# Attention output projection: partial products for more row tiles while the attention tail drains, and an engine choice for the weight split

A Trainium2 kernel in Tile, reviewed for correctness before it was run.

## The reference

~~~python
import jax, jax.numpy as jnp
from jax import lax
import numpy as np
D_MODEL = 1024
BATCH = 1
SEQ = 1024
DEPTH = 2
N_MIXERS = 2
N_ATTN_LAYERS = (DEPTH + 1) // 2
N_HGRN_LAYERS = DEPTH // 2
ATTN_HEAD_DIM = 64
ATTN_HEADS = D_MODEL // ATTN_HEAD_DIM
DILATED_PATTERNS = ((128, 1), (512, 4), (2048, 16))
N_GROUPS = len(DILATED_PATTERNS)
ROPE_THETA = 10000.0
HGRN_EXPAND = 128
HGRN_HEADS = D_MODEL // HGRN_EXPAND
HGRN_DK = HGRN_EXPAND
HGRN_DV = D_MODEL // HGRN_HEADS
HGRN_CHUNK = 64
D_FF = 4 * D_MODEL
LN_EPS = 1e-5
RMS_EPS = 1e-6
DEEPNORM_ALPHA = (2 * DEPTH) ** 0.25
DEEPNORM_BETA = (8 * DEPTH) ** -0.25
kernel_name = 'hybrid_dilated_attn_hgrn2_deepnorm'
F32 = jnp.float32
def layer_norm(x, g, b):
    xf = x.astype(F32)
    mu = jnp.mean(xf, axis=-1, keepdims=True)
    var = jnp.mean(jnp.square(xf - mu), axis=-1, keepdims=True)
    return ((xf - mu) * lax.rsqrt(var + LN_EPS) * g.astype(F32) + b.astype(F32)).astype(x.dtype)
def rotary(x, pos):
    e = x.shape[-1]
    half = e // 2
    inv = ROPE_THETA ** (-jnp.arange(half, dtype=F32) * (2.0 / e))
    ang = pos.astype(F32)[:, None] * inv[None, :]
    cos = jnp.cos(ang)[None, :, None, :]
    sin = jnp.sin(ang)[None, :, None, :]
    xf = x.astype(F32)
    x1, x2 = xf[..., :half], xf[..., half:]
    return jnp.concatenate([x1 * cos - x2 * sin, x2 * cos + x1 * sin], axis=-1).astype(x.dtype)
def dilated_window_attention(q, k, v, window, dilation):
    B, S, H, E = q.shape
    blk = window // dilation
    span = dilation * blk
    s_pad = -(-S // span) * span
    n = s_pad // dilation
    nb = n // blk
    pad = ((0, 0), (0, s_pad - S), (0, 0), (0, 0))
    def to_blocks(t):
        t = jnp.pad(t, pad).reshape(B, n, dilation, H, E).transpose(0, 2, 1, 3, 4)
        return t.reshape(B * dilation, nb, blk, H, E)
    def with_prev(t):
        prev = jnp.pad(t, ((0, 0), (1, 0), (0, 0), (0, 0), (0, 0)))[:, :-1]
        return jnp.concatenate([prev, t], axis=2)
    qb, kb, vb = to_blocks(q), to_blocks(k), to_blocks(v)
    kk, vv = with_prev(kb), with_prev(vb)
    s = jnp.einsum('znqhe,znkhe->znhqk', qb, kk).astype(F32) * (E ** -0.5)
    qi = jnp.arange(blk)[:, None]
    kj = jnp.arange(2 * blk)[None, :]
    dist = qi + blk - kj
    in_band = (dist >= 0) & (dist <= blk)
    kabs = jnp.arange(nb)[:, None, None] * blk + kj[None] - blk
    valid = in_band[None] & (kabs >= 0)
    s = jnp.where(valid[None, :, None], s, -jnp.inf)
    m = jnp.max(s, axis=-1, keepdims=True)
    p = jnp.exp(s - m)
    l = jnp.sum(p, axis=-1, keepdims=True)
    o = jnp.einsum('znhqk,znkhe->znqhe', (p / l).astype(v.dtype), vv)
    lse = (m + jnp.log(l))[..., 0].transpose(0, 1, 3, 2)
    def from_blocks(t):
        t = t.reshape(B, dilation, n, *t.shape[3:]).swapaxes(1, 2)
        return t.reshape(B, s_pad, *t.shape[3:])[:, :S]
    return from_blocks(o), from_blocks(lse)
def dilated_attention_mixer(x, w_in, w_out):
    B, S, _ = x.shape
    proj = (x @ w_in).reshape(B, S, N_GROUPS, 3, ATTN_HEADS, ATTN_HEAD_DIM)
    pos = jnp.arange(S)
    outs, lses = [], []
    for g, (window, dilation) in enumerate(DILATED_PATTERNS):
        q = rotary(proj[:, :, g, 0], pos)
        k = rotary(proj[:, :, g, 1], pos)
        o, lse = dilated_window_attention(q, k, proj[:, :, g, 2], window, dilation)
        outs.append(o)
        lses.append(lse)
    wts = jax.nn.softmax(jnp.stack(lses, axis=0), axis=0)
    o = jnp.einsum('gbsh,gbshe->bshe', wts, jnp.stack(outs, axis=0).astype(F32))
    return o.reshape(B, S, ATTN_HEADS * ATTN_HEAD_DIM).astype(x.dtype) @ w_out
def forget_lower_bounds(lb_logits):
    c = jnp.cumsum(jax.nn.softmax(lb_logits.astype(F32), axis=0), axis=0)
    return c - c[0]
def hgrn2_mixer(x, w_in, w_out, norm_g, lb):
    B, S, _ = x.shape
    H, K, V, C = HGRN_HEADS, HGRN_DK, HGRN_DV, HGRN_CHUNK
    nc = S // C
    q_raw, f_raw, i_raw = jnp.split(x @ w_in, [H * K, 2 * H * K], axis=-1)
    z = f_raw.astype(F32)
    log_f = jnp.logaddexp(jnp.log(lb), jnp.log1p(-lb) + jax.nn.log_sigmoid(z))
    key = (1.0 - lb) * jax.nn.sigmoid(-z)
    q = jax.nn.silu(q_raw.astype(F32))
    v = i_raw.astype(F32)
    def chunks(t, d):
        return t.reshape(B, nc, C, H, d).transpose(0, 3, 1, 2, 4)
    q, key, log_f, v = chunks(q, K), chunks(key, K), chunks(log_f, K), chunks(v, V)
    b = jnp.cumsum(log_f, axis=3)
    q_dec = q * jnp.exp(b)
    k_dec = key * jnp.exp(-b)
    causal = jnp.tril(jnp.ones((C, C), dtype=bool))
    a = jnp.where(causal, jnp.einsum('bhcid,bhcjd->bhcij', q_dec, k_dec), 0.0)
    o_intra = jnp.einsum('bhcij,bhcje->bhcie', a, v)
    b_last = b[:, :, :, -1:, :]
    kv = jnp.einsum('bhcjd,bhcje->bhcde', key * jnp.exp(b_last - b), v)
    chunk_decay = jnp.exp(b_last[:, :, :, 0, :])
    def step(state, inp):
        dec, kv_c = inp
        return dec[..., None] * state + kv_c, state
    s0 = jnp.zeros((B, H, K, V), F32)
    _, states = lax.scan(step, s0, (jnp.moveaxis(chunk_decay, 2, 0), jnp.moveaxis(kv, 2, 0)))
    o_inter = jnp.einsum('bhcid,cbhde->bhcie', q_dec, states)
    o = (o_intra + o_inter).transpose(0, 2, 3, 1, 4).reshape(B, S, H, V)
    o = o * lax.rsqrt(jnp.mean(o * o, axis=-1, keepdims=True) + RMS_EPS) * norm_g.astype(F32).reshape(H, V)
    return o.reshape(B, S, H * V).astype(x.dtype) @ w_out
def squared_relu_mlp(x, w_up, w_down):
    return jnp.square(jax.nn.relu(x @ w_up)) @ w_down
def setup_inputs(seed: int = 0) -> dict:
    key = jax.random.key(seed)
    ks = jax.random.split(key, 13)
    d_attn_in = N_GROUPS * 3 * ATTN_HEADS * ATTN_HEAD_DIM
    d_attn_out = ATTN_HEADS * ATTN_HEAD_DIM
    d_hgrn_in = 2 * HGRN_HEADS * HGRN_DK + HGRN_HEADS * HGRN_DV
    d_hgrn_out = HGRN_HEADS * HGRN_DV
    nrm = lambda k, shape, scale: jax.random.normal(k, shape, F32) * scale
    return {
        'x': nrm(ks[0], (BATCH, SEQ, D_MODEL), 1.0),
        'attn_w_in': nrm(ks[1], (N_ATTN_LAYERS, D_MODEL, d_attn_in), D_MODEL ** -0.5),
        'attn_w_out': nrm(ks[2], (N_ATTN_LAYERS, d_attn_out, D_MODEL), d_attn_out ** -0.5 * DEEPNORM_BETA),
        'hgrn_w_in': nrm(ks[3], (N_HGRN_LAYERS, D_MODEL, d_hgrn_in), D_MODEL ** -0.5),
        'hgrn_w_out': nrm(ks[4], (N_HGRN_LAYERS, d_hgrn_out, D_MODEL), d_hgrn_out ** -0.5 * DEEPNORM_BETA),
        'hgrn_norm_g': 1.0 + nrm(ks[5], (N_HGRN_LAYERS, d_hgrn_out), 0.02),
        'lb_logits': nrm(ks[6], (DEPTH, HGRN_HEADS * HGRN_DK), 0.1),
        'ln_mix_g': 1.0 + nrm(ks[7], (DEPTH, D_MODEL), 0.02),
        'ln_mix_b': nrm(ks[8], (DEPTH, D_MODEL), 0.02),
        'ln_ffn_g': 1.0 + nrm(ks[9], (DEPTH, D_MODEL), 0.02),
        'ln_ffn_b': nrm(ks[10], (DEPTH, D_MODEL), 0.02),
        'ffn_w_up': nrm(ks[11], (DEPTH, D_MODEL, D_FF), D_MODEL ** -0.5),
        'ffn_w_down': nrm(ks[12], (DEPTH, D_FF, D_MODEL), D_FF ** -0.5 * DEEPNORM_BETA),
    }
def reference(x, attn_w_in, attn_w_out, hgrn_w_in, hgrn_w_out, hgrn_norm_g, lb_logits,
              ln_mix_g, ln_mix_b, ln_ffn_g, ln_ffn_b, ffn_w_up, ffn_w_down):
    lbs = forget_lower_bounds(lb_logits)
    for i in range(DEPTH):
        j = i // N_MIXERS
        if i % N_MIXERS == 0:
            y = dilated_attention_mixer(x, attn_w_in[j], attn_w_out[j])
        else:
            y = hgrn2_mixer(x, hgrn_w_in[j], hgrn_w_out[j], hgrn_norm_g[j], lbs[i])
        x = layer_norm(DEEPNORM_ALPHA * x + y, ln_mix_g[i], ln_mix_b[i])
        y = squared_relu_mlp(x, ffn_w_up[i], ffn_w_down[i])
        x = layer_norm(DEEPNORM_ALPHA * x + y, ln_ffn_g[i], ln_ffn_b[i])
    return x
_drawn_inputs = setup_inputs
def setup_inputs(seed=0):
    import zlib
    import numpy as np
    out = dict(_drawn_inputs(seed))
    spreads = {}
    factors = {'hgrn_norm_g': 60.239, 'lb_logits': 8.0}
    for name, (base, spread) in spreads.items():
        noise = np.random.default_rng([zlib.crc32(name.encode()), seed]).standard_normal(out[name].shape)
        drawn = base * np.exp(spread * noise) if base else spread * noise
        out[name] = __import__('jax').numpy.asarray(drawn.astype(out[name].dtype))
    for name, factor in factors.items():
        out[name] = (out[name] * factor).astype(out[name].dtype)
    return out
~~~

## The kernel before

This version passed the check below.

Parts that the change does not touch are left out, as marked.

~~~python
import math
from contextlib import ExitStack
import concourse.bass as bass
import concourse.tile as tile
from concourse import mybir
from concourse.masks import make_identity
from concourse._compat import with_exitstack
F32 = mybir.dt.float32
F32R = mybir.dt.float32r
U8 = mybir.dt.uint8
AF = mybir.ActivationFunctionType
ALU = mybir.AluOpType
AX = mybir.AxisListType
P = 128
D = 1024
S = 1024
NK = D // P
HD = 64
NPAIR = 8
DIL = (1, 4, 16)
GORD = (2, 1, 0)
NG = 3
FF = 4096
NFF = FF // P
ALPHA = 4 ** 0.25
LN_EPS = 1e-5
RMS_EPS = 1e-6
CH = 64
NCH = S // CH
NSLOT = 50
NPRE = 2
PREA = 3
SPILL = (6, 5)
NKA = (6, 6)
EARLY = (2, 0)
NAHEAD = 8
NSTAY = 4
LATE = 2
LATEH = 2
LOADH = 7
SPLITH = 4
LAG = 5
LOADUP = 6
SPLITUP = 3
HOLD = 5
LOADDN = 8
SPLITDN = 2
SPLIT3 = 4
SHIFT = 4
LOADW = 8
SPLITW = 5
UNIT0 = 3
RESIDENT = 2
LOADV = 10
COMBV = 7
SPLITV = 5
LOWV = 3
LEADT = 8
SIZES = (3, 3, 3, 3, 3, 3, 3, 3)
ROPES = {3: ((-5, -3, -3, -1, 1, 2), (2, 4, 4, 5, 7, 8), (9, 11, 11, 12, 14, 15)),
         2: ((-4, -2, -2, -1, 1, 2), (2, 4, 4, 5, 7, 8))}
OFFS = (4, 6, 7, 9, 10, 12)
STATS = (11, 12, 14)
MIX = (18, 19, 19, 21, 22, 23, 24, 24, 25, 25, 26, 26, 27, 27)
TAIL = (ROPES[3], OFFS, STATS, MIX)
TSTEP = 7
@with_exitstack
def trunk_kernel(
    ctx: ExitStack,
    tc: tile.TileContext,
    x: bass.AP,
    xT: bass.AP,
    w_attn: bass.AP,
    w_attn_v: bass.AP,
    w_attn_out: bass.AP,
    w_hgrn: bass.AP,
    w_hgrn_v: bass.AP,
    w_hgrn_out: bass.AP,
    hgrn_g: bass.AP,
    lb_logits: bass.AP,
    ln_mix_g: bass.AP,
    ln_mix_b: bass.AP,
    ln_ffn_g: bass.AP,
    ln_ffn_b: bass.AP,
    w_up: bass.AP,
    w_down: bass.AP,
    cos_t: bass.AP,
    sin_t: bass.AP,
    masks: bass.AP,
    cmask: bass.AP,
    smask: bass.AP,
    bsel: bass.AP,
    out: bass.AP,
):
    nc = tc.nc
    cp = ctx.enter_context(tc.tile_pool(name="cp", bufs=1))
    up = ctx.enter_context(tc.tile_pool(name="up", bufs=NSLOT))
    wp = ctx.enter_context(tc.tile_pool(name="wp", bufs=3))
    sp = ctx.enter_context(tc.tile_pool(name="sp", bufs=4))
    ps = ctx.enter_context(tc.tile_pool(name="ps", bufs=1, space=bass.MemoryType.PSUM))
    dp = ctx.enter_context(tc.tile_pool(name="dp", bufs=1, space=bass.MemoryType.DRAM))
    def U(name, dt=F32):
        return up.tile([P, 1024], dt, name=name, tag="u")
    def bank(tag, name):
        return ps.tile([P, 512], F32, name=name, tag=tag, bufs={"mm": 3, "s": 2, "pt": 2, "o": 1}[tag])
    def small(shape, name, bufs=4, dt=F32):
        return sp.tile(shape, dt, name=name, tag=name, bufs=bufs)
    act = nc.scalar.activation
    class in_order:
        def __init__(self, engines):
            self.engines = engines
        def __enter__(self):
            self.first = len(nc.cur_bb.bb.instructions)
        def __exit__(self, *_):
            before = {}
            for i in list(nc.cur_bb.bb.instructions)[self.first:]:
                if i.engine in self.engines:
                    if i.engine in before:
                        tc.add_manual_dep(i, before[i.engine], mybir.DependencyInfo(
                            mybir.DependencyClass.NoSync, mybir.DependencyReason.DATA), reason="in_order")
                    before[i.engine] = i.name
    nc.scalar.preload_act_table_set("natural_log_exp_and_others")
    ident = cp.tile([P, P], F32, name="ident")
    make_identity(nc, ident)
    eps_ln = cp.tile([P, 1], F32, name="eps_ln")
    nc.gpsimd.memset(eps_ln, LN_EPS)
    eps_rms = cp.tile([P, 1], F32, name="eps_rms")
    nc.gpsimd.memset(eps_rms, RMS_EPS)
    one = cp.tile([P, 1], F32, name="one")
    nc.gpsimd.memset(one, 1.0)
    def split(raw, hi, lo):
        act(hi, raw, AF.Copy)
        nc.vector.tensor_sub(lo, raw, hi.bitcast(F32))
    def w_load(ap, name):
        raw = U(name + "r")
        nc.sync.dma_start(raw, ap)
        hi = U(name + "h", F32R)
        lo = U(name + "l", F32R)
        split(raw, hi, lo)
        return hi, lo
    class XT:
        def __init__(self, name):
            self.hi = [U(name + "h", F32R) for _ in range(NK // 2)]
            self.lo = [U(name + "l", F32R) for _ in range(NK // 2)]
        def h(self, k, c=slice(0, 512)):
            return self.hi[k // 2][:, (k % 2) * 512 + c.start:(k % 2) * 512 + c.stop]
        def l(self, k, c=slice(0, 512)):
            return self.lo[k // 2][:, (k % 2) * 512 + c.start:(k % 2) * 512 + c.stop]
    def new_xT(half, name):
        return XT(name)
    def proj(w, xs):
# ... lines 152 to 158 left out
        return o
    def rows(ps_t, a, w, t, dm, ks, start, stop):
        n = len(ks)
        for i, k in enumerate(ks):
            ah, al = a[k]
            wh, wl = w[k][:2]
            c = slice(dm * 512, dm * 512 + 512)
            nc.tensor.matmul(ps_t, ah(t), wh[:, c], start=start and i == 0, stop=False)
            nc.tensor.matmul(ps_t, ah(t), wl[:, c], start=False, stop=False)
# ... lines 168 to 172 left out
    def ln_math(z, gB, bB, store=None):
# ... lines 174 to 186 left out
        if store is not None:
# ... lines 188 to 191 left out
            return
        act(z, z, AF.Copy, scale=w[:, 3:4])
        nc.gpsimd.tensor_add(z, z, bB)
    def z_tr(z):
        out_ = []
# ... lines 197 to 203 left out
    def put(his, los, src, c, eng=None):
        src = src.rearrange("p (k c) -> p k c", c=P)
        for i in range(2):
            hi = his[i].rearrange("p (k c) -> p k c", c=512)[:, :, c]
            lo = los[i].rearrange("p (k c) -> p k c", c=512)[:, :, c]
            act(hi, src[:, 2 * i:2 * i + 2], AF.Copy)
            (eng or nc.vector).tensor_sub(lo, src[:, 2 * i:2 * i + 2], hi.bitcast(F32))
    def ln_tr(t, z, xs):
        x_ = xs[t // 4]
        c = slice((t % 4) * P, (t % 4) * P + P)
        for j, pt in enumerate(z_tr(z)):
            put(x_.hi[2 * j:2 * j + 2], x_.lo[2 * j:2 * j + 2], pt, c)
    class Fast:
        def __init__(self, name, all4=False):
# ... lines 218 to 231 left out
        def add(self, t, z):
            half, c = t // 4, slice((t % 4) * P, (t % 4) * P + P)
            first = not self.seen or self.seen[0] == half
            self.seen.append(half)
            v, g = nc.vector, nc.gpsimd
            p0, p1 = z_tr(z)
            def scratch(n):
                return wp.tile([P, 512], F32, name=f"fs{n}", tag="p" if n % 2 else "pts")
# ... lines 240 to 248 left out
            if first:
                a, b = ("11", "21") if half == 0 else ("12", "22")
                act(self.keep(a, t), p0, AF.Copy)
                act(self.keep(b, t), p1, AF.Copy)
                return
            t1, t2, t3, t4 = (scratch(n) for n in (1, 2, 3, 4))
            if half == 1:
                w12 = scratch(0)
                act(w12, p0, AF.Copy)
                v.tensor_sub(t3, p1, w12)
                g.tensor_sub(t1, w12, self.keep("11", t))
# ... lines 260 to 273 left out
    def parts_of(src, name):
        t = U(name, F32R)
        split(src, t[:, 0:512], t[:, 512:1024])
        return t
    def attention(pre, hc):
# ... lines 279 to 289 left out
        ORDA = (2, 1, 6, 7, 4, 5, 3)
        seq = [(gi, i, j) for gi in range(len(groups)) for i in ORDA for j in range(SIZES[gi])]
        L, R = slice(0, 512), slice(512, 1024)
# ... lines 293 to 295 left out
        NV = len(vp)
# ... lines 297 to 299 left out
        xtd = dp.tile([7, 2, P, 2048], F32, name="xtd")
# ... lines 301 to 306 left out
        def make_T(i):
            g = nc.gpsimd
            if i == 5:
                xr["T1"] = [U("xT1") for _ in range(2)]
# ... lines 311 to 324 left out
            hi = [U("xh", F32R) for _ in range(2)]
            lo = [U("xl", F32R) for _ in range(2)]
            made[i] = hi, lo
            if i in (1, 2):
                for q in range(2):
                    for c in (L, R):
                        split(src[q][:, c], hi[q][:, c], lo[q][:, c])
                        yield
                return
            for q in range(2):
                act(hi[q], src[q], AF.Copy)
            yield
            for q in range(2):
                nc.vector.tensor_sub(lo[q], src[q], hi[q].bitcast(F32))
                yield
        def keep_T(i):
            for n, part in enumerate(made[i]):
                for q in range(2):
                    nc.gpsimd.dma_start(xtd[i - 1, n][:, q * 1024:(q + 1) * 1024], part[q].bitcast(F32))
        def get_T(e, n):
            if e >= len(uses):
# ... lines 346 to 363 left out
        def split_w_(n):
# ... lines 365 to 380 left out
            t = H[n] = U("H", F32R)
            act(t[:, L], src, AF.Copy)
            lows[n] = src
        lows = {}
# ... lines 385 to 407 left out
        def split_v(u):
# ... lines 409 to 412 left out
            t = vH[u] = U("H", F32R)
            act(t[:, L], src, AF.Copy)
            vlows[u] = src
        def low_v(u):
# ... lines 417 to 419 left out
        def values(n, c):
# ... lines 421 to 426 left out
            bs = vbank[side]
            hi, lo = opT[n]
            rowwise = n >= NV - 2
            for q, k in ((c, x) for x in range(4)) if rowwise else ((x, c) for x in range(4)):
# ... lines 431 to 433 left out
                nc.tensor.matmul(o, hi[k // 2][:, xs], w[:, R], start=False, stop=False, skip_group_check=True)
                nc.tensor.matmul(o, lo[k // 2][:, xs], w[:, L], start=False, stop=end and k == 3, skip_group_check=True)
            for q in ((c,) if rowwise else range(4) if c == 3 else ()):
                name, new, add, done = {2: ("c11", 1, 0, 0), 1: ("c11", 0, 1, 1), 5: ("c22", 1, 0, 0), 6: ("c12", 1, 0, 0),
# ... lines 438 to 443 left out
                else:
                    act(d, bs[q], AF.Copy)
                if done:
                    t, ch = {"c11": (q, 0), "c12": (4 + q, 0), "c21": (q, 1), "c22": (4 + q, 1)}[name]
                    nc.gpsimd.dma_start(vda[g, 4 * ch:4 * ch + 4, t * P:(t + 1) * P, :].rearrange("r p c -> p r c"),
                                      d.rearrange("p (r c) -> p r c", c=P))
        def fetch_v(pr, g):
# ... lines 451 to 463 left out
        mask = cp.tile([P, 384], F32, name="mask")
        sel = cp.tile([P, NG * P], F32R, name="bsel")
        frow = U("frow", F32R)
        mdram = dp.tile([NPAIR, NG, 2, 2, S], F32, name="mdram")
# ... lines 468 to 471 left out
        def constants2():
            selw = wp.tile([P, 512], F32, name="selw", tag="p")[:, :NG * P]
            nc.sync.dma_start(selw, bsel)
            nc.gpsimd.tensor_copy(sel, selw)
            nc.gpsimd.memset(frow.bitcast(F32), 0.0)
        def cls(tl, g):
            d = DIL[g]
# ... lines 479 to 491 left out
        def pieces(pr, g, qT, kT, vn, og, sS):
# ... lines 493 to 495 left out
            def qk(b0):
# ... lines 497 to 506 left out
                for j in range(2):
# ... lines 508 to 511 left out
                    p = wp.tile([P, 2, 256], F32, name="p", tag="p")
# ... lines 513 to 520 left out
            def ptr(b):
# ... lines 522 to 528 left out
                pts = wp.tile([P, 512], F32, name="pts", tag="pts")
                act(pts[:, :2 * nb * P], pt[:, :2 * nb * P], AF.Copy)
                st["pt", b] = pts
            def pv(b):
# ... lines 533 to 544 left out
                if b % 4 == 3:
                    hb = b // 4
                    d = DIL[g]
                    if d == 1:
                        act(og[:, hb * 512:(hb + 1) * 512], o, AF.Copy)
                    else:
                        r = d // 2
                        act(og.rearrange("p (n r) -> p r n", r=d)[:, hb * r:(hb + 1) * r, :],
                            o.rearrange("p (r n) -> p r n", r=r), AF.Copy)
            return [
                [lambda: qk(0)],
# ... lines 556 to 561 left out
        def combine_tr(pr, g, sS, ml):
            pt = bank("pt", "mpt")
            nc.tensor.transpose(pt[:32, 0:P], sS.rearrange("p w a b -> p (w a b)"), ident)
            sr = small([32, P], "sr", 2)
            act(sr, pt[:32, 0:P], AF.Copy)
            yield
            md = mdram[pr, g]
# ... lines 569 to 580 left out
        def combine(pr, ml):
# ... lines 582 to 602 left out
            fh = wp.tile([P, 512], F32R, name="fh", tag="p")[:16, :NG * P].rearrange("p (g t) -> p g t", t=P)
            fl = wp.tile([P, 512], F32R, name="fl", tag="pts")[:16, :NG * P].rearrange("p (g t) -> p g t", t=P)
            act(fh, l, AF.Copy)
            yield
            v.tensor_sub(fl, l, fh.bitcast(F32))
            yield
            for g in range(NG):
                for i, f in enumerate((fh, fl)):
                    r = 4 * g + 2 * i
                    nc.sync.dma_start(frow[r:r + 2, :].bitcast(F32).rearrange("h (i t) -> h i t", t=P),
# ... lines 613 to 638 left out
        def product(n):
# ... lines 640 to 643 left out
            o, w = acc[j], H.pop(n)
            hi, lo = opT[tuse[n]]
            for k in range(4):
                wh, wl = w[:, k * P:(k + 1) * P], w[:, 512 + k * P:512 + (k + 1) * P]
                c = slice(k % 2 * 512, k % 2 * 512 + 512)
                nc.tensor.matmul(o, wh, hi[k // 2][:, c], start=begin and k == 0, stop=False, skip_group_check=True)
                nc.tensor.matmul(o, wh, lo[k // 2][:, c], start=False, stop=False, skip_group_check=True)
                nc.tensor.matmul(o, wl, hi[k // 2][:, c], start=False, stop=end and k == 3, skip_group_check=True)
            v = nc.vector
# ... lines 653 to 657 left out
            if i == 2:
                act(ex[:, L], o, AF.Copy)
            elif i == 1:
                v.tensor_add(ex[:, L], o, ex[:, L])
            elif i == 6:
                act(ex[:, R], o, AF.Copy)
            elif i == 7:
                act(ey[:, R], o, AF.Copy)
            elif i == 4:
                act(ey[:, L], o, AF.Copy)
            elif i == 5:
                v.tensor_add(ey[:, R], o, ey[:, R])
# ... lines 670 to 735 left out
            e = n + 1
            if e in building:
                next(building[e], None)
                if c == 3:
                    opT[e] = made[uses[e]]
            if c == 1 and uses[n] not in uses[:n] and uses[n] not in (2, 1)[:RESIDENT]:
                keep_T(uses[n])
            e = (u + LEADT) // 4
            if u % 4 == LEADT % 4 and e < NV and uses[e] in uses[:e]:
                get_T(e, 0)
                get_T(e, 1)
            for x in range(u + 4, 4 * NV):
                (g, i), k = vp[x // 4], x % 4
                if whens[x] - LOADV == u and g:
                    if i == 2:
                        load_v(g, 4 + k)
                    elif i == 1:
                        load_v(g, k)
            if u == 4 * NV - 8:
                constants()
            values(n, c)
            for x in range(4, 4 * NV):
                if max(whens[x] - LOWV, 0) == u and whens[x] >= LOWV:
                    low_v(x)
            for x in range(4, 4 * NV):
                if max(whens[x] - COMBV, 0) == u:
                    comb_v(x)
            for x in range(4, 4 * NV):
                if max(whens[x] - SPLITV, 0) == u:
                    split_v(x)
                    if whens[x] < LOWV:
                        low_v(x)
            m = u - (4 * NV - LOADW)
            if m >= 0:
                load_w(m)
            m = u - (4 * NV - SPLITW)
            if m >= 0:
                split_w_(m)
                if m >= 2:
                    low_w(m - 2)
        for e in (NV, NV + 1):
            for h in range(2):
                if e not in opT or opT[e] is not made.get(uses[e]):
                    get_T(e, h)
        for n in range(len(seq)):
            gi, i, j = seq[n]
            load_w(n + LOADW)
            if j == SIZES[gi] - 2:
                get_T(tuse[n] + 2, 0)
            if j == SIZES[gi] - 1:
                get_T(tuse[n] + 2, 1)
            if n == 18:
                constants2()
            if n == 36:
                hc.append(hgrn_consts())
            if n == len(seq) - 2 * PREA - 3:
                early = pre(oN)
            if n >= len(seq) - 2 * PREA - 1:
                next(early, None)
            product(n)
            for f in fill.pop(n, []):
                f()
            low_w(n + SPLITW - 2)
            split_w_(n + SPLITW)
            if i == 4 and j == SIZES[gi] - 1:
                base = n + 1 + 2 * SIZES[gi]
                work = [unit_work(gi, a, base) for a in range(SIZES[gi])]
                for a in range(SIZES[gi]):
                    adds, rope_of, core, stats, mix = work[a]
                    steps = [f for t in range(2) for f in (lambda rope_of=rope_of, t=t: rope_of(t),
                                                           lambda adds=adds, t=t: adds[t][0](),
                                                           lambda adds=adds, t=t: adds[t][1]())]
                    last = gi == len(groups) - 1
                    tb = TAIL if last else (ROPES[SIZES[gi]], OFFS, STATS, MIX)
                    for k, f in zip(tb[0][a], steps):
                        at(base + k, f)
                    for ks, fs in zip(tb[1:], (core, stats, mix)):
                        for k, f in zip(ks, fs):
                            at(base + (TSTEP if last else 7) * a + k, f)
        order.__exit__()
        lists = [fill.get(n, []) for n in range(len(seq), max(fill) + 1)]
        return oN, lists
    class Out:
        def __init__(self, w_dram, name, mixer):
            self.w_dram, self.name, self.mixer = w_dram, name, mixer
            self.w, self.raw, self.xo = {}, {}, [None, None]
        def load_w(self, k):
            raw = U("wor")
            self.w[k] = (U("woh", F32R), U("wol", F32R), raw)
            self.split_w(k, 0)
        def pre_steps(self, oN):
            for k in range(PREA):
                self.load(k, oN, 0)
                raw = U("wor")
                self.w[k] = (None, None, raw)
                nc.sync.dma_start(raw[:, :512], self.w_dram[k][:, :512])
            def steps():
                for k in range(PREA):
                    raw = self.w[k][2]
                    hi, lo = U("woh", F32R), U("wol", F32R)
                    self.w[k] = hi, lo, raw
                    split(raw[:, :512], hi[:, :512], lo[:, :512])
                    yield
                    self.split_k(k, 0)
                    yield
            return steps()
        def split_w(self, k, dm):
            hi, lo, raw = self.w[k]
            c = slice(dm * 512, dm * 512 + 512)
            nc.sync.dma_start(raw[:, c], self.w_dram[k][:, c])
            split(raw[:, c], hi[:, c], lo[:, c])
            if dm == 1:
                self.w[k] = (hi, lo)
        def load(self, k, oN, h):
            if k >= SPILL[self.mixer]:
                self.raw[k] = oN[k]
                return
            self.raw[k] = U("onr")
            c = slice(h * 512, h * 512 + 512)
            nc.sync.dma_start(self.raw[k][:, c], oN[k][:, c])
        def split_k(self, k, h):
            if self.xo[h] is None:
                self.xo[h] = new_xT(h, self.name + "o")
            split(self.raw[k][:, h * 512:(h + 1) * 512], self.xo[h].h(k), self.xo[h].l(k))
        def pre(self, oN):
            for k in range(NPRE):
                self.load(k, oN, 0)
                self.load_w(k)
            for k in range(NPRE):
                self.split_k(k, 0)
    def outproj_ln(pr, oN, fill, resid, gB_ap, bB_ap, keep):
        a = {}
        w = pr.w
        xo = pr.xo
        name = pr.name
        split_k = pr.split_k
        for k in range(NK):
            a[k] = (lambda t, k=k: xo[t // 4].h(k, slice((t % 4) * P, (t % 4) * P + P)),
                    lambda t, k=k: xo[t // 4].l(k, slice((t % 4) * P, (t % 4) * P + P)))
        nka = NKA[pr.mixer]
        for k in range((PREA, NPRE)[pr.mixer], nka):
            pr.load(k, oN, 0)
            pr.load_w(k)
            split_k(k, 0)
        for k in range(nka):
            pr.split_w(k, 1)
        z = []
        def load_z(t):
            while len(z) <= min(t, 7):
                zt = U("z")
                nc.sync.dma_start(zt, resid(len(z)))
                z.append(zt)
        load_z(2)
        parts = {}
        total = max(len(fill), 1)
        count = [0, 0]
        ticks = 3 * nka + 5 * 7
        def tick():
            count[0] += 1
            while fill and count[1] * ticks < count[0] * total:
                for f in fill.pop(0):
                    f()
                count[1] += 1
        def stage_a(tiles, ks):
            os = [bank("mm", "pmm") for _ in tiles]
            for k in ks:
                for (t, dm), o in zip(tiles, os):
                    rows(o, a, w, t, dm, (k,), k == ks[0], k == ks[-1])
                    tick()
            for (t, dm), o in zip(tiles, os):
                c = slice(dm * 512, dm * 512 + 512)
                nc.vector.scalar_tensor_tensor(z[t][:, c], z[t][:, c], ALPHA, o, op0=ALU.mult, op1=ALU.add)
                parts[t, dm] = ks
        ahead = [k for k in range(NK)]
        def ready(k):
            return len(oN) > k and oN[k] is not None
        def second(n):
            for _ in range(n):
                if ahead and ready(ahead[0]):
                    k = ahead.pop(0)
                    pr.load(k, oN, 1)
                    split_k(k, 1)
        ks = list(range(nka))
        stage_a([(0, 0), (1, 0), (2, 0)], ks)
        for n, (t, dm) in enumerate([(0, 1), (1, 1), (2, 1), (3, 0), (3, 1)]):
            load_z(max(t, 1) + 1)
            if n in (1, 3) and len(w) < NK:
                k = len(w)
                pr.load_w(k)
                pr.split_w(k, 1)
            k = len(ks)
            if k < 7 and ready(k) and k < len(w):
                pr.raw[k] = oN[k]
                split_k(k, 0)
                ks = ks + [k]
            stage_a([(t, dm)], ks)
            if n >= EARLY[pr.mixer]:
                second(2)
        while len(w) < NK:
            k = len(w)
            pr.load_w(k)
            pr.split_w(k, 1)
        while fill:
            for f in fill.pop(0):
                f()
        for k in range(len(ks), NK):
            pr.raw[k] = oN[k]
            split_k(k, 0)
        gB = bcast_rows(gB_ap, "gB")
        bB = bcast_rows(bB_ap, "bB")
        second(NK)
        xn = Fast(name + "f")
        def tr(t):
            xn.add(t, z[t])
        def fin(t, dms=(0, 1)):
            load_z(t)
            for dm in dms:
                o = bank("mm", "pmm")
                c = slice(dm * 512, dm * 512 + 512)
                old = parts.get((t, dm), [])
                rows(o, a, w, t, dm, [k for k in range(NK) if k not in old], True, True)
                if old:
                    nc.vector.tensor_add(z[t][:, c], o, z[t][:, c])
                else:
                    nc.vector.scalar_tensor_tensor(z[t][:, c], z[t][:, c], ALPHA, o, op0=ALU.mult, op1=ALU.add)
            if 1 in dms:
                ln_math(z[t], gB, bB)
                nc.sync.dma_start(keep[t * P:(t + 1) * P, :], z[t])
        fin(0)
        fin(4, (0,))
        fin(1)
        fin(4, (1,))
        fin(2)
        fin(5, (0,))
        fin(3)
        tr(0)
        fin(5, (1,))
        tr(1)
        tr(2)
        fin(6, (0,))
        tr(3)
        fin(6, (1,))
        fin(7)
        late = []
        for t in (4, 5, 6, 7):
            late += [None] * LATE + [lambda t=t: tr(t)]
        return xn, late
    def ffn(li, xf, late, res, gB_ap, bB_ap, last, pre=None):
        hd = hds[li]
        SRC = ("A11", "A12", "S4", "A22", "S1", "S2", "S3")
        NB = ("11", "21", "22", "T4", "T1", "T2", "T3")
        NP = NFF // 2
        v, g = nc.vector, nc.gpsimd
        L, R = slice(0, 512), slice(512, 1024)
        seq = [(p, i) for p in range(NAHEAD) for i in (1, 2)]
        seq += [(p, i) for p in range(NAHEAD) for i in (6, 5, 7, 4, 3)]
        seq += [(p, i) for p in range(NAHEAD, NP) for i in (1, 6, 2, 7, 5, 4, 3)]
        raw, comb, H = {}, {}, {}
        st = [{} for _ in range(NP)]
        def key(p, half, i):
            return p, half, p < NAHEAD and i < 3
        def load_up(n):
            if n >= len(seq):
                return
            p, i = seq[n]
            if i == 6 and NSTAY <= p < NAHEAD:
                t = st[p]["a"] = U("upa")
                nc.sync.dma_start(t[:, L], p1d[li, p])
                nc.sync.dma_start(t[:, R], hd[0, p])
            for half in (0,) if i < 3 else (0, 1):
                k = key(p, half, i)
                if k not in raw:
                    raw[k] = U("w" + "ab"[half])
                    nc.sync.dma_start(raw[k], w_up[li, p + half * NP])
        def split_up(n):
            if n >= len(seq):
                return
            p, i = seq[n]
            wa = raw[key(p, 0, i)]
            a11, a12 = wa[:, L], wa[:, R]
            if i < 3:
                high_up(p, i, (a11, a12)[i - 1])
                return
            wb = raw[key(p, 1, i)]
            a21, a22 = wb[:, L], wb[:, R]
            if i in (6, 7):
                c1 = wp.tile([P, 512], F32, name="wc1", tag="p")
                c2 = wp.tile([P, 512], F32, name="wc2", tag="pts")
                if i == 6:
                    v.tensor_add(c1, a21, a22)
                    v.tensor_sub(c2, c1, a11)
                    comb[p] = {5: c1, 6: c2}
                else:
                    v.tensor_sub(c1, a11, a21)
                    v.tensor_sub(c2, a12, comb[p][6])
                    comb[p].update({7: c1, 3: c2})
            high_up(p, i, a22 if i == 4 else comb[p][i])
        def high_up(p, i, src):
            t = H[p, i] = U("H", F32R)
            act(t[:, L], src, AF.Copy)
            lows.append((t, src))
        lows = []
# ... lines 1038 to 1060 left out
        def product_up(n):
# ... lines 1062 to 1070 left out
            if i == 1:
                act(p1, o, AF.Copy)
                if NSTAY <= p < NAHEAD:
                    nc.sync.dma_start(p1d[li, p], p1)
# ... lines 1075 to 1108 left out
        ORD = (1, 6, 7, 5, 4, 2)
        PASS = ((0, 1), (2,), (3,))
# ... lines 1111 to 1149 left out
        def split_down(n):
# ... lines 1151 to 1156 left out
            if n - HOLD in begun:
                for i in list(nc.cur_bb.bb.instructions)[first:]:
                    tc.add_manual_dep(i, begun[n - HOLD], mybir.DependencyInfo(
                        mybir.DependencyClass.NoSync, mybir.DependencyReason.DATA), reason="hold")
        def split_step(n):
            i, j, qs = steps[n]
            t, r = rows_.pop(n)
            if i == 3:
                S_ = wp.tile([P, 512], F32R, name="d3s", tag="pts")
                split(t, S_[:, 0:256], S_[:, 256:512])
                if r is not None:
                    keepT[j] = parts_of(r, "dT3")
# ... lines 1169 to 1173 left out
            S_ = parts_of(t, "dS")
# ... lines 1175 to 1192 left out
        def product_down(n):
# ... lines 1194 to 1200 left out
            begin, end = j == 0 and i in (1, 5, 6, 2), j == NP - 1 and i in (1, 2, 3, 4)
            for n_, q in enumerate(qs):
                h, l = sh[:, n_ * P:(n_ + 1) * P], sl[:, n_ * P:(n_ + 1) * P]
                nc.tensor.matmul(o[q], h, T_[:, L], start=begin, stop=False, skip_group_check=True)
# ... lines 1205 to 1231 left out
        def after(n):
# ... lines 1233 to 1241 left out
            if j == NP - 1:
                if i == 1:
                    for q in range(4):
                        act(piece("p1", q), x_[q], AF.Copy)
                elif i == 6:
                    for q in range(4):
# ... lines 1248 to 1337 left out
    def hgrn_consts():
        lg = cp.tile([P, 2, 8], F32, name="lg")
        nc.sync.dma_start(lg, lb_logits)
        cc = {}
        def c8(name):
            cc[name] = cp.tile([P, 8], F32, name="hc_" + name)
# ... lines 1344 to 1347 left out
        e = cp.tile([P, 2, 8], F32, name="hc_e")
# ... lines 1349 to 1372 left out
        A = safe_ln(lb, "A")
        cut(A, lb, "Am")
        C = safe_ln(oml, "C")
# ... lines 1376 to 1386 left out
        CA = c8("CA")
        v.tensor_sub(CA, C, A)
        g = cp.tile([P, 8], F32, name="hg")
        nc.sync.dma_start(g, hgrn_g)
        cm = cp.tile([P, 512], U8, name="cm")
        cmf = wp.tile([P, 512], F32, name="cmf", tag="p")
# ... lines 1393 to 1395 left out
    class HgrnW:
# ... lines 1397 to 1412 left out
        def load(self, i, p):
            f, q = w_hgrn[8 + p], w_hgrn[p]
            L, R = slice(0, 512), slice(512, 1024)
            g = nc.gpsimd
            if i == 2:
                a = self.raw["A", p] = U("wa")
# ... lines 1419 to 1431 left out
            elif i == 7:
                t = self.raw["4", p] = U("w4")
                nc.sync.dma_start(t[:, L], q[:, R])
        def split(self, i, p):
            name, half = {2: ("A", 1), 1: ("A", 0), 5: ("Y", 0), 7: ("Y", 1), 6: ("Z", 0), 3: ("Z", 1), 4: ("4", 0)}[i]
            src = self.raw[name, p][:, half * 512:half * 512 + 512]
            if i in (1, 7, 3):
                t = self.H[i, p] = U("H", F32R)
                hi, lo = t[:, 0:512], t[:, 512:1024]
                act(hi, src, AF.Copy, scale=-1.0)
                nc.vector.scalar_tensor_tensor(lo, src, -1.0, hi.bitcast(F32), op0=ALU.mult, op1=ALU.subtract)
            else:
                if i in (2, 5, 6, 4, 99):
                    t = self.H[i, p] = U("H", F32R)
                    hi, lo = t[:, 0:512], t[:, 512:1024]
                    act(hi, src, AF.Copy)
                    nc.gpsimd.tensor_sub(lo, src, hi.bitcast(F32))
                else:
                    self.H[i, p] = parts_of(src, "H")
    def hgrn(xf, late, consts, pre, hw):
        A, C, CA, gT, cm = consts
        v = nc.vector
        L, R = slice(0, 512), slice(512, 1024)
        aTt = U("aT")
        nc.gpsimd.memset(aTt, 0.0)
        aTs = [aTt[:, 0:512], aTt[:, 512:1024]]
        sm = U("smask")
        nc.sync.dma_start(sm, smask)
        def head_pieces(hd, kd, kd2, qd, dec, oN):
# ... lines 1461 to 1464 left out
            def trans(src, name):
                d = U(name)
                for j in range(2):
                    pt = bank("pt", "hpt")
                    for i in range(4):
                        b = j * 4 + i
                        nc.tensor.transpose(pt[:, i * P:(i + 1) * P], src[:, b * P:(b + 1) * P], ident)
                    act(d[:, j * 512:(j + 1) * 512], pt, AF.Copy)
                st[name] = d
            def amat(j):
# ... lines 1475 to 1500 left out
            def omat(j):
# ... lines 1502 to 1512 left out
                sq = wp.tile([P, 512], F32, name="sq", tag="p")
# ... lines 1514 to 1523 left out
                on = wp.tile([P, 512], F32, name="on", tag="pts")
# ... lines 1525 to 1591 left out
        NB = ("11", "21", "22", "T4", "T1", "T2", "T3")
        F, Q, B, cur, vt = {}, {}, {}, {}, {}
        events = {}
        def value_rows(ch, h, q, s_):
# ... lines 1596 to 1604 left out
            if s_:
# ... lines 1606 to 1608 left out
                dst = vt[0][:, (q % 2) * 512:(q % 2) * 512 + 512]
                act(dst, o, AF.Copy)
                nc.sync.dma_start(vd[4 * ch:4 * ch + 4, :, t, :].rearrange("h p c -> p h c"),
                                  dst.rearrange("p (h c) -> p h c", c=P))
        def product(i, p):
# ... lines 1614 to 1623 left out
            if i == 2:
                F[p] = U("ze")
                act(F[p][:, R], o, AF.Copy)
            elif i == 1:
                v.tensor_sub(F[p][:, R], F[p][:, R], o)
            elif i == 5:
                Q[p] = U("qe")
                act(Q[p][:, L], o, AF.Copy)
            elif i == 3:
                act(F[p][:, L], o, AF.Copy, scale=-1.0)
            elif i == 6:
                v.tensor_sub(F[p][:, L], F[p][:, L], o)
            elif i == 7:
                v.tensor_add(Q[p][:, L], o, Q[p][:, L])
            else:
                act(Q[p][:, R], o, AF.Copy)
        def at(n, f):
            events.setdefault(n, []).append(f)
        vsteps = {0: hw.v_steps(0), 16: hw.v_steps(1)}
        steps = None
        for n, job in enumerate(plan):
            if n in vsteps:
                steps = vsteps[n]
# ... lines 1647 to 1678 left out
            if n + SPLITH < len(plan) and len(plan[n + SPLITH]) == 2:
                hw.split(*plan[n + SPLITH])
        assert not late
        last = max(events)
        return oN, [events.get(n, []) for n in range(len(plan), last + 1)]
    ond = dp.tile([2, NK, P, S], F32, name="ond")
    vd = dp.tile([8, P, NK, P], F32, name="vd")
    vda = dp.tile([NG, NPAIR, S, P], F32, name="vda")
    hds = [dp.tile([7, NFF // 2, P, 512], F32, name=f"hd{i}") for i in range(2)]
    p1d = dp.tile([2, NAHEAD, P, 512], F32, name="p1d")
    x1d = dp.tile([S, D], F32, name="x1d")
    x3d = dp.tile([S, D], F32, name="x3d")
    x5d = dp.tile([S, D], F32, name="x5d")
# ... lines 1692 to 1704 left out
def _constants():
# ... lines 1706 to 1721 left out
    cmask = np.tile(cm, (1, 4))
# ... lines 1723 to 1756 left out
def kernel(**inputs):
# ... lines 1758 to 1764 left out
    args = [nc.dram_tensor(k, v.shape, _mybir.dt.from_np(v.dtype), kind="ExternalInput").ap()
            for k, v in arrays.items()]
    o = nc.dram_tensor("out_0_dram", (S, D), F32, kind="ExternalOutput").ap()
# ... lines 1768 to 1772 left out
~~~

## The change

The output projection after attention already computes partial products for row tiles 0 to 3 while the last pair of heads is finished from the `fill` list. The change adds a per-mixer list `EXTRA`, which for attention also takes row tiles 4 and 5 in both column halves, so the tensor engine has more work to place between the tail's steps. `ticks` grows to spread the tail over the longer stretch. `POOLW` lets the low part of the output weights be computed on GpSimd; it is off for both mixers.

~~~diff
--- before.py
+++ after.py
@@ -28,12 +28,14 @@
 CH = 64
 NCH = S // CH
 NSLOT = 50
 NPRE = 2
+POOLW = (0, 0)
 PREA = 3
 SPILL = (6, 5)
 NKA = (6, 6)
 EARLY = (2, 0)
+EXTRA = ([(4, 0), (4, 1), (5, 0), (5, 1)], [])
 NAHEAD = 8
 NSTAY = 4
 LATE = 2
 LATEH = 2
@@ -842,9 +844,10 @@
         def split_w(self, k, dm):
             hi, lo, raw = self.w[k]
             c = slice(dm * 512, dm * 512 + 512)
             nc.sync.dma_start(raw[:, c], self.w_dram[k][:, c])
-            split(raw[:, c], hi[:, c], lo[:, c])
+            act(hi[:, c], raw[:, c], AF.Copy)
+            (nc.gpsimd if POOLW[self.mixer] else nc.vector).tensor_sub(lo[:, c], raw[:, c], hi[:, c].bitcast(F32))
             if dm == 1:
                 self.w[k] = (hi, lo)
         def load(self, k, oN, h):
             if k >= SPILL[self.mixer]:
@@ -888,9 +891,10 @@
         load_z(2)
         parts = {}
         total = max(len(fill), 1)
         count = [0, 0]
-        ticks = 3 * nka + 5 * 7
+        extra = EXTRA[pr.mixer]
+        ticks = 3 * nka + (5 + len(extra)) * 7
         def tick():
             count[0] += 1
             while fill and count[1] * ticks < count[0] * total:
                 for f in fill.pop(0):
@@ -916,9 +920,9 @@
                     pr.load(k, oN, 1)
                     split_k(k, 1)
         ks = list(range(nka))
         stage_a([(0, 0), (1, 0), (2, 0)], ks)
-        for n, (t, dm) in enumerate([(0, 1), (1, 1), (2, 1), (3, 0), (3, 1)]):
+        for n, (t, dm) in enumerate([(0, 1), (1, 1), (2, 1), (3, 0), (3, 1)] + extra):
             load_z(max(t, 1) + 1)
             if n in (1, 3) and len(w) < NK:
                 k = len(w)
                 pr.load_w(k)
~~~

## The check

The check is the build for the chip, then a run in the instruction-level simulator with its race detector on. The run must end, and the outputs must be finite and agree with the reference within bounds. The ways it can end:

A. it passes
B. a data race: two accesses to the same memory (SBUF, PSUM or DRAM) that nothing orders, a PSUM bank conflict among them
C. a semaphore race: a wait that different increments can meet, or an increment or clear that is not ordered with a wait and can change what the wait sees
D. deadlock or hang: instructions wait on each other for ever, whether the build finds the cycle, the simulator stops, or the run times out
E. NaN or inf turns up in an output or on the way
F. wrong values: finite, but they differ from the reference by more than the check allows
G. a read of memory that was never written or still holds another tile's data, or an access out of bounds
H. the build refuses the kernel: no space, an operand or instruction that the hardware rules do not allow, or a check of the builder such as low-precision accumulation
I. the chip stops the program with an error

## The review, before the run

**Weight split.** `split_w` now spells out `split` as an `act` copy and a `tensor_sub`. With `POOLW = (0, 0)` the subtraction stays on `nc.vector`, so engine, operands and order are unchanged. Safe.

**HGRN mixer.** `EXTRA[1]` is `[]`, so its loop and `ticks` are as before. Safe.

**PSUM.** Each added `stage_a` takes one "mm" bank of three. It starts the group with `k == ks[0]`, stops it with `k == ks[-1]`, and drains it into `z[t]` through `scalar_tensor_tensor`. No group stays open across trips. Safe.

**Completion in `fin`.** `parts[t, dm] = ks` records what was summed. `fin(4, …)` and `fin(5, …)` add only the missing `k` and take the `tensor_add` branch, so ALPHA is applied once. `ks = ks + [k]` makes a new list, so older records do not change. Safe.

**Residual tiles.** `load_z(max(t, 1) + 1)` reaches index 6, below the cap of 7. `fin` later finds them present.

**Operands of the new tiles.** This is the place to trust least. Row tiles 4 and 5 read `xo[t // 4]`, that is `xo[1]`, whose parts are written only by `second`. Tiles 0 to 3 read `xo[0]`, written by `split_k(k, 0)`. The list `ks` tracks only the first half: it grows right after `split_k(k, 0)`, and nothing checks that `split_k(k, 1)` has run.

The progress of `second`, with `EARLY[0] = 2` and two per trip, is:
- n=2 writes k=0,1.
- n=3 writes k=2,3.
- n=4 writes k=4,5.

At n=5, tile (4, 0), exactly k=0..5 exist in `xo[1]`. That suffices only if `ks` is still 0..5.

The growth of `ks` depends on when `oN[6]` is ready:
- A group has 21 products, and `base` is `21*(gi+1)`.
- Pair 5 must finish by step 167, because `outproj_ln` loads k=5 before any fill. That matches 126 + 14 + 27.
- Pair 6 therefore finishes by 147 + 41 = 188, which is list index 20. Pair 7 ends at 209, so `total` is 42.
- `ticks` is now 18 + 9·7 = 81. Index 20 is popped once 20·81 < count·42, at tick 39.
- The first stage gives 18 ticks and n=0..3 give six each, so tick 39 falls inside n=3.
- `len(w)` is 6 at the start and becomes 7 at n=1 and 8 at n=3, so `k < len(w)` holds for k=6.

So at n=4 the test `k < 7 and ready(k) and k < len(w)` passes, and `ks` becomes 0..6. Trip n=4 uses it for (3, 1), which is right because `split_k(6, 0)` has just run. Its `second(2)` then takes 4 and 5.

At n=5, `stage_a([(4, 0)], ks)` runs `rows` with k=6 and reads `xo[1].h(6)` and `.l(6)`. These are columns of `hi[3]` and `lo[3]`, shared only with k=7. No instruction has written either tile. `split_k(6, 1)` comes in the `second(2)` after that `stage_a`.

Dependencies follow code order. The matmul has no producer to wait for, and the later split becomes a write after the read. A tile gets its slot at its first write, so these operands are memory without this tile's data: a missing slot, an earlier tile's bytes or NaN.

The old loop never read `xo[1]`; `fin(4, …)` came after `second(NK)`. Becoming ready later would help only if `oN[6]` appeared during n=5 or after, and index 20 is too early for that.

**Slots.** The "u" tag has 50. Near the end of the loop the live tiles are 16 for `w`, 16 for `xo` and 7 for `z`, or 39 before the attention tail. The tail now drains while more of these are held. That is tight and a smaller risk of a build-time deadlock. A read of an unallocated tile could also surface as a scheduling stall or a builder refusal.

Chances: A 5%, B 2%, C 1%, D 15%, E 5%, F 4%, G 59%, H 8%, I 1%.

Forecast: G.

## The result

The version read memory that it had not written, or went out of bounds.

~~~text
RuntimeError: Attempt to read data for sbuf tensor aoh_9738 (id: 1337) accessed memory that's potentially conflicting with
  - aoh_8793 (line 105, id: 1221)
~~~

## The repair

A later version passed the same check. Against the failing version:

~~~diff
--- before.py
+++ after.py
@@ -926,19 +926,19 @@
             if n in (1, 3) and len(w) < NK:
                 k = len(w)
                 pr.load_w(k)
                 pr.split_w(k, 1)
             k = len(ks)
             if k < 7 and ready(k) and k < len(w):
                 pr.raw[k] = oN[k]
                 split_k(k, 0)
                 ks = ks + [k]
-            stage_a([(t, dm)], ks)
+            stage_a([(t, dm)], [k for k in ks if t < 4 or k not in ahead])
             if n >= EARLY[pr.mixer]:
                 second(2)
         while len(w) < NK:
             k = len(w)
             pr.load_w(k)
             pr.split_w(k, 1)
         while fill:
             for f in fill.pop(0):
                 f()
~~~

## Why

The fault lies in the new entries of `EXTRA`, taken through a loop whose list `ks` describes only the first half of the rows. `stage_a([(t, dm)], ks)` multiplies every `k` in `ks`. For row tiles 4 and 5 the operand is `xo[t // 4]`, which is `xo[1]`. The list grows in the lines `split_k(k, 0)` and `ks = ks + [k]`, and these write only `xo[0]`. The parts of `xo[1]` come from `second`, which pops `k` from `ahead` and calls `split_k(k, 1)`.

The two fall out of step as follows. With `EARLY[0] = 2`, `second(2)` runs at the end of trips n=2, 3 and 4. By the first added trip, n=5 with tile (4, 0), at most k=0..5 of `xo[1]` exist. If `oN[6]` is ready when the test `k < 7 and ready(k) and k < len(w)` runs at n=5 or before, `ks` already holds 6. By the tick count, with `total` 42 and `ticks` 81, list index 20 is popped at tick 39. The first stage gives 18 ticks and each early trip gives six, so tick 39 falls in n=3. This count rests on the last mixing step being what sets `oN[6]`.

At n=5 the matmul for k=6 then reads `hi[3]` of `xo[1]`. In code order the first write of that tile is in the `second(2)` call that follows. The read has no producer to wait for, and the bytes at that address belong to another tile.

The message fits. `self.name + "o"` followed by `"h"` ends in `oh`, so both `aoh` tiles are high parts of the split attention output. The four high tiles of one `XT` are made together, and 9738 and 8793 are 945 apart. It is an inference that the first belongs to `xo[1]` and the second to `xo[0]`.

The slot reuse fits too. `fin` skips each `k` recorded in `parts`, so the last reads of k=0..5 in `xo[0]` are at (3, 1), trip n=4. `hi[0]`, `hi[1]` and `hi[2]` of `xo[0]` then become free for a later tile.

The repair is one line: `[k for k in ks if t < 4 or k not in ahead]`. For tiles 4 and 5 it keeps only those `k` that `second` has popped and split, so every matmul follows its producer in code order. `stage_a` takes its start and stop flags from the list it is given and stores that list in `parts`. `fin` therefore adds the missing `k` later, and the sum stays complete. This cures the fault and does not merely hide it from the checker. Tiles 0 to 3 keep the old list because of `t < 4`.

`POOLW`, the rewritten `split_w` and the `ticks` formula are untouched by the repair. The version that passed kept them, so they are not the fault. `ticks` paces the whole tail, and it bears on this fault through when `oN[6]` becomes ready.

The message names neither an instruction nor a `k`. Which high tile `aoh_8793` was, and the exact trip in which `oN[6]` became ready, are not settled. The code admits k=6 alone, in trip n=5 alone. A failing case in which `oN[6]` becomes ready only after the n=5 test would not occur, because `second` would then write k=6 before any later trip used it.

## On a chip

Yes, by the code: the matmul would take whatever bytes the slot holds, such as another tile's operand, and since `parts` records k=6 as done, `fin` would never replace that term, so the sum for row tile 4 would be wrong in its first column half before `ln_math` takes the row. This rests on the code alone and was not run on a chip.

## The review in hindsight

The review named the fault and the right letter. The deciding step was separating the two records of progress: "The list `ks` tracks only the first half", and "nothing checks that `split_k(k, 1)` has run". Counting `second` trip by trip then gave k=0..5 in `xo[1]` against `ks` of 0..6 at n=5. The repair adds exactly the missing check, through `ahead`. Of the outcomes the review listed for the read, "an earlier tile's bytes" is the one reported.

One real flaw is in the slot count. It keeps 16 tiles "for `xo`" near the end of the loop. `fin` for tiles 0 to 3 skips k=0..5, so three high and three low tiles of `xo[0]` have their last read at (3, 1). From the added trips on, the 39 drops by six. The same release explains why an `aoh` tile's memory could be handed to another `aoh` tile. The readiness of `oN[6]` by tick 39 depends on left-out lines. The run bears out only that it was ready by the test at n=5.

## What to carry to other kernels

When a loop is extended to new items, check which buffer each new item reads and which list claims that buffer is filled. A list that tracks one half of a double structure says nothing about the other half. Count both producers trip by trip up to each new consumer. A tile framework orders a read only after writes that precede it in code, so a read placed ahead of its first write gets no wait for that write and can land on an earlier tile's bytes.
